# A change to a kernel

A Trainium2 kernel in raw Bass. Each change is traced through the code before it is run; then its result is given, and at the end why.

## The inputs

From the reference program:

~~~python
D_MODEL = 1024
BATCH = 1
SEQ = 256
DEPTH = 2
N_MIXERS = 2
DN_HEADS = 8
DN_HEAD_DIM = 128
DN_DIM = DN_HEADS * DN_HEAD_DIM
DN_CONV = 4
DN_CHUNK = 64
DN_IN = 4 * DN_DIM + 2 * DN_HEADS
MB_HEADS = 8
MB_HEAD_DIM = D_MODEL // MB_HEADS
MB_DIM = MB_HEADS * MB_HEAD_DIM
MB_BLOCK = 256
MB_TOPK = 3
MB_QCHUNK = 16
D_FF = 4 * D_MODEL
RMS_EPS = 1e-6
N_DN_LAYERS = (DEPTH + 1) // 2
N_MB_LAYERS = DEPTH // 2
DEPTH_2 = 1
CHUNK = 64
Q_BLOCK = 128
MEM_LEN = 256
HEAD_DIM = 64
BR_W = 512
N_BRANCH = 4
A_HEADS = BR_W // (2 * HEAD_DIM)
F_HEADS = BR_W // HEAD_DIM
CONV_W = BR_W
CONV_K = 31
SC_W = BR_W
SC_K = 3
IN_COLS = 3 * BR_W + (3 * BR_W + F_HEADS) + 2 * CONV_W + 3 * SC_W
X_HEADS = 4
X_HEAD_DIM = 128
X_W = X_HEADS * X_HEAD_DIM
D_FF_2 = 2816
FFN_K = 3
EPS = 1e-6
_drawn_inputs = setup_inputs
def setup_inputs(seed=0):
    out = dict(first_inputs(seed))
    for name, value in second_inputs(seed + 1).items():
        if name != "x":
            out[name + "_2"] = value
    return out
def setup_inputs(seed=0):
    import zlib
    import numpy as np
    out = dict(_drawn_inputs(seed))
    spreads = {}
    factors = {'dn_out_norm_g': 3.51,
     'b_fgt_2': 33.992,
     'lam_q1_2': 7.963,
     'lam_k1_2': 5.698,
     'lam_k2_2': 5.034,
     'diff_norm_2': 2.888,
     'b_glu_2': 8.0,
     'conv_dw_b_2': 4.078,
     'conv_ln_g_2': 2.929,
     'conv_ln_b_2': 8.0,
     'b_gate_2': 8.0,
     'ffn_dw_b_2': 3.634,
     'mlp_norm_g': 2.805}
    for name, (base, spread) in spreads.items():
        noise = np.random.default_rng([zlib.crc32(name.encode()), seed]).standard_normal(out[name].shape)
        drawn = base * np.exp(spread * noise) if base else spread * noise
        out[name] = __import__('jax').numpy.asarray(drawn.astype(out[name].dtype))
    for name, factor in factors.items():
        out[name] = (out[name] * factor).astype(out[name].dtype)
    return out
~~~

## The kernel

This version passes the check below. Parts that the changes do not touch are left out, as marked.

~~~python
from contextlib import ExitStack
import concourse.bass as bass
from concourse import mybir
F32 = mybir.dt.float32
F32R = mybir.dt.float32r
I32 = mybir.dt.int32
ALU = mybir.AluOpType
ACT = mybir.ActivationFunctionType
AX = mybir.AxisListType.X
P = 128
T = 256
NT = T // P
D = 1024
KT = D // P
RING = 4
RAW = 2
AHEAD = 3
UNIT = 2048
NEG = -1.0e30
EPS = 1e-6
class Mark:
    def __init__(self, sem, value, step=0):
        self.sem, self.value, self.step = sem, value, step
        self.done = (sem, value)
# ... lines 25 to 38 left out
class Use:
    def __init__(self, bank, n, step=0):
        self.bank, self.n, self.step, self.ps = bank, n, step, bank.ps
        self.filled, self.freed = bank.filled, bank.freed
        self.done = (bank.freed, n + 1)
# ... lines 44 to 47 left out
        self.ps, self.filled, self.freed, self.count = ps, filled, freed, 0
# ... lines 49 to 58 left out
    def add(self, k):
        self.n += k
        return k
class Part:
    def __init__(self, pe=None, act=None, dve=None, pool=None, acc=None, ready=None, parts=None,
# ... lines 64 to 66 left out
        self.acc, self.ready, self.parts = acc, ready, parts
        self.uba, self.uss, self.squares, self.on_d, self.y = uba, uss, squares, on_d, y
        self.pe_cum, self.dve_cum, self.uc, self.last = pe_cum, dve_cum, uc, last
        self.pe_turn, self.act_copy, self.ahead, self.rows = pe_turn, act_copy, ahead, rows
class Block:
    def __init__(self, U, use=None, dst=None, tokens=False, scale=1.0, uses=None):
        self.U, self.use, self.dst, self.tokens, self.scale, self.uses = U, use, dst, tokens, scale, uses
class Norm:
    def __init__(self, act_tile, dve_before, dve_after, pool_tile, g, pe=None, act_parts=None, dve_parts=None,
                 parts=None, ready=None, pe_tile=None, act_part=None, dve_part=None, dve_half=None, hi=None):
# ... lines 77 to 79 left out
        self.parts, self.ready = parts, ready
        self.pe_tile, self.act_part, self.dve_part, self.dve_half = pe_tile, act_part, dve_part, dve_half
        self.hi = hi
class Attention:
    def __init__(self, e, scores, max, exp, normalise, turn, turned, values, y_hi, y_lo, diff, ready,
                 squares=None, root=None, scaled=None, turn_y=None):
        self.e, self.diff, self.ready = e, diff, ready
# ... lines 87 to 90 left out
def build(nc, A, out):
    ctx = ExitStack()
    with ctx:
# ... lines 94 to 100 left out
        whi = sb("whi", [P, RING, UNIT], F32R)
        wlo = sb("wlo", [P, RING, UNIT], F32R)
# ... lines 103 to 142 left out
        hi_ready, lo_ready, unit_begun = sem("hi_ready"), sem("lo_ready"), sem("unit_begun")
# ... lines 144 to 154 left out
        norm_kinds = [[Signal(sem(f"{kind}_{what}")) for what in ("sums", "means", "roots")]
                      for kind in ("turned", "product", "in_place")]
# ... lines 157 to 185 left out
        def unit_loop(iterations, srcs):
            assert len(srcs) % RING == 0
# ... lines 188 to 193 left out
        def load(sp, U, src, n=0, i=0):
            s = U % RAW
            if U >= RAW:
                sp.wait_ge(lo_ready, at_unit(U - RAW + 1, n, i))
# ... lines 198 to 201 left out
        def split_hi(act, U, n=0, i=0):
# ... lines 203 to 205 left out
            s = V % RING
            r = V % RAW
            act.wait_ge(raw_in[r], 16 * (V // RAW + 1) + (16 * (n // RAW) * i if n else 0))
            if V >= RING:
                act.wait_ge(unit_begun, at_unit(V - RING + 2, n, i))
            nc.scalar.activation(whi[:, s, :], raw[:, r, :], ACT.Copy).then_inc(hi_ready, 1)
        def split_lo(dve, U, n=0, i=0):
# ... lines 213 to 215 left out
            s = V % RING
            dve.wait_ge(hi_ready, at_unit(V + 1, n, i))
            nc.vector.tensor_tensor(wlo[:, s, :], raw[:, V % RAW, :], f32(whi[:, s, :]),
                                    ALU.subtract).then_inc(lo_ready, 1)
        first_in, first_hi, first_lo = sem("first_in"), Signal(sem("first_hi")).next(), Signal(sem("first_lo")).next()
        FIRST = [slice(0, UNIT // 2), slice(UNIT // 2, UNIT)]
# ... lines 222 to 225 left out
        def first_split_hi(act, half):
            act.wait_ge(raw_in[0] if half else first_in, 16)
            nc.scalar.activation(whi[:, 0, FIRST[half]], raw[:, 0, FIRST[half]], ACT.Copy)\
                .then_inc(hi_ready if half else first_hi.sem, 1)
        def first_split_lo(dve, half):
# ... lines 231 to 234 left out
            nc.vector.tensor_tensor(wlo[:, 0, FIRST[half]], raw[:, 0, FIRST[half]], f32(whi[:, 0, FIRST[half]]),
                                    ALU.subtract).then_inc(lo_ready if half else first_lo.sem, 1)
        def first_product(pe, use, norm):
            xhi, xlo, _ = x_narrow
            wh, wl = wview(whi, 0, KT), wview(wlo, 0, KT)
            pe.wait_ge(use.freed, use.n)
            for half in range(2):
# ... lines 242 to 248 left out
                for f, k in tiles:
                    fs = slice(f * P, (f + 1) * P)
                    ins = pe.matmul(use.ps[:, f * T:(f + 1) * T], wh[:, k, fs], xhi[:, k, :], start=(f == 0 and k == 0),
# ... lines 252 to 254 left out
                if half:
                    pe.wait_ge(lo_ready, 1)
                else:
                    pe.wait_ge(first_lo.sem, first_lo.value)
                for f, k in tiles:
                    fs = slice(f * P, (f + 1) * P)
                    pe.matmul(use.ps[:, f * T:(f + 1) * T], wl[:, k, fs], xhi[:, k, :], start=False, stop=False,
# ... lines 262 to 264 left out
                for f, k in tiles:
                    fs = slice(f * P, (f + 1) * P)
                    ins = pe.matmul(use.ps[:, f * T:(f + 1) * T], wh[:, k, fs], xlo[:, k, :], start=False,
                                    stop=(f == 1 and k == KT - 1), skip_group_check=True)
            ins.then_inc(use.filled, 1)
        def mm3(pe, o, shi, slo, mhi, mlo, first, last, begins_unit=False):
            ins = pe.matmul(o, shi, mhi, start=first, stop=False, skip_group_check=True)
            if begins_unit:
                ins.then_inc(unit_begun, 1)
            pe.matmul(o, shi, mlo, start=False, stop=False, skip_group_check=True)
            return pe.matmul(o, slo, mhi, start=False, stop=last, skip_group_check=True)
# ... lines 276 to 278 left out
        def narrow_product(pe, use):
            xhi, xlo, _ = x_narrow
            for k in range(KT):
                ins = mm3(pe, use.ps[:, 0:T], smh[:, k, :], sml[:, k, :], xhi[:, k, :], xlo[:, k, :], k == 0,
# ... lines 283 to 294 left out
        def wview(w, s, k):
            return w[:, s, :].rearrange("p (k n) -> p k n", k=k)
        def after_norm_product(pe, use, wh, wl, ahi, alo, norm):
            def product(f, k, w, x, start=False, stop=False):
                return pe.matmul(use.ps[:, f * T:(f + 1) * T], w[:, k, f * P:(f + 1) * P], x[:, k, :], start=start,
                                 stop=stop, skip_group_check=True)
            for half in range(2):
# ... lines 302 to 304 left out
                for f, k in tiles:
                    ins = product(f, k, wh, ahi, start=(f == 0 and k == 0))
                    if f == 0 and k == 0:
                        ins.then_inc(unit_begun, 1)
                    product(f, k, wl, ahi)
                for q in (half, 2 + half):
                    pe.wait_ge(norm.parts[q].freed, norm.parts[q].n + 1)
                for f, k in tiles:
                    ins = product(f, k, wh, alo, stop=(f == 1 and k == KT - 1))
            ins.then_inc(use.filled, 1)
        def gemm_features(pe, U, use, ahi, alo, n=0, i=0, kts=KT, wk0=0, begins=True, norm=None):
            s = U % RING
            pe.wait_ge(lo_ready, at_unit(U + 1, n, i))
            if use.n:
                pe.wait_ge(use.freed, use.at(i))
            wh, wl = wview(whi, s, KT), wview(wlo, s, KT)
            if norm:
                after_norm_product(pe, use, wh, wl, ahi, alo, norm)
                return
            for f, k in [(f, k) for f in range(2) for k in range(kts)]:
                fs = slice(f * P, (f + 1) * P)
                ins = mm3(pe, use.ps[:, f * T:(f + 1) * T], wh[:, wk0 + k, fs], wl[:, wk0 + k, fs],
                          ahi[:, k, :], alo[:, k, :], f == 0 and k == 0,
                          f == 1 and k == kts - 1, begins and f == 0 and k == 0)
# ... lines 329 to 331 left out
        def wide_features(pe, U, uses, n=0, i=0, norm=None, between=None):
            s = U % RING
            pe.wait_ge(lo_ready, at_unit(U + 1, n, i))
            wh, wl = wview(whi, s, KT), wview(wlo, s, KT)
            def low_weights(f, k, start):
                return pe.matmul(uses[f].ps[:, 0:T], wl[:, k, f * P:(f + 1) * P], x_wide[0][:, k, :], start=start,
                                 stop=False, skip_group_check=True)
            def high_weights(f, k, stop):
                return pe.matmul(wide_sums(uses[f]), wh[:, k, f * P:(f + 1) * P], x_wide[2][:, :, k, :], start=False,
# ... lines 341 to 360 left out
            else:
                for f in range(2):
# ... lines 363 to 371 left out
                    if between and f == 0:
                        between(pe)
        def copy_low(act, dst, uses, copied, i=0, f=None):
# ... lines 375 to 383 left out
        def add_low(dve, dst, uses, copied, i=0, f=None):
# ... lines 385 to 388 left out
        def features_part(pe, U, use, ahi, alo, first, last):
            s = U % RING
            if first == 0:
                pe.wait_ge(lo_ready, U + 1)
                if use.n:
                    pe.wait_ge(use.freed, use.n)
            wh, wl = wview(whi, s, KT), wview(wlo, s, KT)
            for n in range(first, last):
                f, k = n // KT, n % KT
                fs = slice(f * P, (f + 1) * P)
                ins = mm3(pe, use.ps[:, f * T:(f + 1) * T], wh[:, k, fs], wl[:, k, fs], ahi[:, k, :], alo[:, k, :],
                          n == 0, n == 2 * KT - 1, n == 0)
            if last == 2 * KT:
                ins.then_inc(use.filled, 1)
        def tile_product(pe, U, tok, norm, t, view):
            xhi, xlo, _ = view
            s = U % RING
            if t == 0:
                pe.wait_ge(lo_ready, U + 1)
                if tok.n:
                    pe.wait_ge(tok.freed, tok.n)
            wh, wl = wview(whi, s, KT), wview(wlo, s, KT)
            o, ts = tok.ps[:, t * T:(t + 1) * T], slice(t * P, (t + 1) * P)
            for half in range(2):
                pe.wait_ge(norm.hi[2 * t + half].sem, norm.hi[2 * t + half].value)
                for k in range(4 * half, 4 * half + 4):
                    ins = pe.matmul(o, xhi[:, k, ts], wh[:, k, :], start=(t == 0 and k == 0), stop=False,
                                    skip_group_check=True)
                    if t == 0 and k == 0:
                        ins.then_inc(unit_begun, 1)
                    pe.matmul(o, xhi[:, k, ts], wl[:, k, :], start=False, stop=False, skip_group_check=True)
            for half in range(2):
                part = norm.parts[2 * t + half]
                pe.wait_ge(part.freed, part.n + 1)
                for k in range(4 * half, 4 * half + 4):
                    ins = pe.matmul(o, xlo[:, k, ts], wh[:, k, :], start=False, stop=(t == 1 and k == KT - 1),
                                    skip_group_check=True)
            if t == 1:
                ins.then_inc(tok.filled, 1)
        def act_tokens(act, tok):
            act.wait_ge(tok.filled, tok.n + 1)
            nc.scalar.activation(tok_rows, tok.ps[:, :], ACT.Copy).then_inc(tok.freed, 1)
        def turn_tokens(pe, tok, use):
            pe.wait_ge(tok.freed, tok.n + 1)
            if use.n:
                pe.wait_ge(use.freed, use.n)
            for f in range(2):
                for t in range(NT):
                    ins = pe.transpose(use.ps[:, f * T + t * P:f * T + t * P + P],
                                       tok_rows[:, t * T + f * P:t * T + f * P + P], ident[:, :])
            ins.then_inc(use.filled, 1)
        def turn_tokens_apart(pe, tok, uses):
            pe.wait_ge(tok.freed, tok.n + 1)
            for f in range(2):
                if uses[f].n:
                    pe.wait_ge(uses[f].freed, uses[f].n)
                for t in range(NT):
                    ins = pe.transpose(uses[f].ps[:, t * P:t * P + P],
                                       tok_rows[:, t * T + f * P:t * T + f * P + P], ident[:, :])
                ins.then_inc(uses[f].filled, 1)
        def gemm_tokens(pe, U, use, ahi, alo, between=None):
            s = U % RING
            pe.wait_ge(lo_ready, U + 1)
            if use.n:
                pe.wait_ge(use.freed, use.n)
            wh, wl = wview(whi, s, KT), wview(wlo, s, KT)
            for t in range(NT):
                for k in range(KT):
                    ts = slice(t * P, (t + 1) * P)
                    ins = mm3(pe, use.ps[:, t * T:(t + 1) * T], ahi[:, k, ts], alo[:, k, ts],
                              wh[:, k, :], wl[:, k, :], t == 0 and k == 0, t == 1 and k == KT - 1,
                              t == 0 and k == 0)
                if between and t == 0:
                    between(pe)
            ins.then_inc(use.filled, 1)
        def gemm_rows(pe, U, uses, ahi, alo, first=False, last=False, n=0, i=0):
            s = U % RING
            pe.wait_ge(lo_ready, at_unit(U + 1, n, i))
            wh, wl = wview(whi, s, 2), wview(wlo, s, 2)
            order = [(k, t) for t in range(NT) for k in range(2)] if last else \
                [(k, t) for k in range(2) for t in range(NT)]
            for k, t in order:
                ts = slice(t * P, (t + 1) * P)
                for c in range(2):
                    cs = slice(c * 512, (c + 1) * 512)
                    use = uses[2 * t + c]
                    if first and k == 0 and use.n:
                        pe.wait_ge(use.freed, use.n)
                    ins = mm3(pe, use.ps[:, :], ahi[:, k, ts], alo[:, k, ts], wh[:, k, cs],
                              wl[:, k, cs], first and k == 0, last and k == 1,
# ... lines 479 to 512 stand in the diff
            [A["ffn_dw_2"][0].rearrange("j (k p) -> (j k) p", p=P)[0:128, :]],
            [A["ffn_dw_2"][0].rearrange("j (k p) -> (j k) p", p=P)[128:132, :],
             A["ffn_dw_b_2"][0].rearrange("(k p) -> k p", p=P), A["b_glu_2"][0].rearrange("(k p) -> k p", p=P),
             A["conv_dw_b_2"][0].rearrange("(k p) -> k p", p=P), A["conv_ln_g_2"][0].rearrange("(k p) -> k p", p=P),
             A["conv_ln_b_2"][0].rearrange("(k p) -> k p", p=P), A["sc_w_2"][0].rearrange("j (k p) -> (j k) p", p=P),
             A["diff_norm_2"], A["dn_out_norm_g"]],
            [A["conv_dw_2"][0].rearrange("j (k p) -> (j k) p", p=P)],
        ]
        g_rows = [sum(x.shape[0] for x in g) for g in groups]
        fc = sb("fc", [P, 4 * P])
        convw = fc[:, 0:96].rearrange("p (j k) -> p j k", j=4)
        b_gate = fc[:, 96:128]
        ffn_w = fc[:, 128:260].rearrange("p (j k) -> p j k", j=3)
        ffn_b, b_glu, dw_b, ln_g, ln_b = fc[:, 260:304], fc[:, 304:312], fc[:, 312:316], fc[:, 316:320], fc[:, 320:324]
        sc_w = fc[:, 324:336].rearrange("p (j k) -> p j k", j=3)
        diff_g, dn_gn = fc[:, 336:337], fc[:, 337:338]
        dw_w = fc[:, 384:508].rearrange("p (j k) -> p j k", j=31)
        sml_rows = sb("sml_rows", [P, 288])
        lam_in = sml_rows[:, 0:256]
        bfgt, alog, dtb = sml_rows[:, 256:264], sml_rows[:, 264:272], sml_rows[:, 272:280]
        small = [
            (alog, A["dn_a_log"].broadcast_to((P, 8))),
            (dtb, A["dn_dt_bias"].broadcast_to((P, 8))),
            (bfgt, A["b_fgt_2"].broadcast_to((P, 8))),
            (lam_in[:, 0:64], A["lam_q1_2"].broadcast_to((P, 64))),
            (lam_in[:, 64:128], A["lam_k1_2"].broadcast_to((P, 64))),
            (lam_in[:, 128:192], A["lam_q2_2"].broadcast_to((P, 64))),
            (lam_in[:, 192:256], A["lam_k2_2"].broadcast_to((P, 64))),
        ]
        stage_rows = common[:, 6144:6656].rearrange("p (g n) -> p g n", g=4)
        for g_, group in enumerate(groups):
            r_ = 0
            for src_ in group:
                small.append((stage_rows[r_:r_ + src_.shape[0], g_, :], src_))
                r_ += src_.shape[0]
        x_tile, ba_in, fg_in = [sem("x_in0"), sem("x_in1")], sem("ba_in"), sem("fg_in")
        N_SMALL = len(small)
        def smalls_loaded(eng):
            eng.wait_ge(const_in, 16 * N_SMALL)
        def constants_built(eng):
            eng.wait_ge(consts_built, 1)
        trio = [common[:, 1536 * p_:1536 * (p_ + 1)] for p_ in range(2)]
        lanes = [common[:, 3072 + 384 * x:3072 + 384 * (x + 1)] for x in range(4)]
        conv_u = common[:, 4608:4608 + 4 * 286].rearrange("p (f t) -> p f t", f=4)
        conv_y = common[:, 5752:5752 + 1024].rearrange("p (f t) -> p f t", f=4)
        gate_rows = hhi.rearrange("p a k n -> p (a k n)").rearrange("p (r n) -> p r n", r=8)
        xk = common[:, 7800:7800 + 1024].rearrange("p (f t) -> p f t", f=4)
        xv = common[:, 8824:8824 + 1024].rearrange("p (t n) -> p t n", t=2)
        tok_rows = common[:, 5632:6144]
        norm_x = common[:, 0:2048].rearrange("p (t n) -> p t n", t=2)
        hid_r = common[:, 2048:3072].rearrange("p (b n) -> p b n", b=2)
        hid_q = common[:, 3072:4096].rearrange("p (b n) -> p b n", b=2)
        gains = []
        gain_marks = []
        gain_units = []
        gain_row = sem("gain_row")
        def take_gain(ap):
            gains.append(ap)
            gain_units.append(state["U"])
            return len(gains) - 1
        def load_gain(pool, g, units=0):
            if g < len(gains):
                if units:
                    pool.wait_ge(lo_ready, gain_units[g - 2] + units)
                if g >= 2:
                    pool.wait_ge(gain_marks[g - 2].sem, gain_marks[g - 2].value)
                pool.dma_start(gain[:, g % 2, :], gains[g].broadcast_to((P, D))).then_inc(gain_in[g % 2], 16)
        def gain_loaded(eng, g):
            eng.wait_ge(gain_in[g % 2], 16 * (g // 2 + g % 2))
        def gain_buf(g):
            return gain[:, g % 2, :]
        norm_count = [0]
        class RootMean:
            def __init__(self, kind):
                self.c = 2 * norm_count[0]
                norm_count[0] += 1
                self.ss = kind[0].many(2 * NT)
                self.ms, self.rs = (x.many(NT) for x in kind[1:])
        HALF = [slice(0, 512), slice(512, 1024)]
        def act_squares(act, r, t, k, src, unused):
# ... lines 593 to 667 left out
        def add_rows(uses):
# ... lines 669 to 674 left out
            return Norm(None, dve_tile, None, None, None, ready=lambda t, k: uses[2 * t + k].done)
        def add_normed_rows(uses, g_ap):
# ... lines 677 to 703 left out
            return Norm(act_tile, dve_before, dve_after, lambda pool, t: pool_root(pool, r, t), g,
                        ready=lambda t, k: marks[2 * t + k].done)
        def norm_in_place(src_ready, g_ap):
# ... lines 707 to 721 left out
            return Norm(act_tile, lambda dve, t: dve_mean_square(dve, r, t), dve_after, lambda pool, t: pool_root(pool, r, t), g,
                        ready=lambda t, k: marks[2 * t + k].done)
# ... lines 724 to 737 left out
        def act_hand_over(act, norm, last, kv=None):
# ... lines 739 to 749 left out
        def dve_hand_over(dve, add, norm, last, kv=None):
# ... lines 751 to 773 left out
        def act_hand_over_of_two(act, product, norm, last):
            product.act_tile(act, 0)
            norm.act_tile(act, 0)
            product.act_tile(act, 1)
# ... lines 778 to 783 left out
        def dve_hand_over_of_two(dve, product, norm, last):
            dve_tile_of(dve, 0, product)
            norm.dve_before(dve, 0)
            norm.dve_after(dve, 0)
            product.dve_before(dve, 1)
            product.dve_after(dve, 1)
# ... lines 790 to 802 left out
        def mlp(up, down, norm):
# ... lines 804 to 843 left out
            def pe_f(pe):
# ... lines 845 to 847 left out
                gemm_rows(pe, d0, acc, hhi[:, 0], hlo[:, 0], first=True)
# ... lines 849 to 859 left out
                gemm_rows_by_tile(pe, dl, acc, [(hhi[:, p_], hlo[:, p_]) for p_ in range(2)],
                                  [[x.done] for x in lo_t])
# ... lines 862 to 911 left out
        HALF_ROWS = [slice(0, 64), slice(64, P)]
# ... lines 913 to 924 left out
        def deltanet_in(norm):
# ... lines 926 to 989 left out
            def act_square(act, u):
                act.wait_ge(silus[u].sem, silus[u].value)
                s2 = slice(2 * u, 2 * u + 2)
# ... lines 993 to 1089 left out
            def pool_in(pool):
                for x in (1, 0):
                    cs = slice(16 * x, 16 * x + 16)
                    pool.wait_ge(ust[x].freed, ust[x].n + 1)
                    nc.gpsimd.tensor_tensor(rsq[:, cs], msn[:, cs], mhalf[:, 0:16], ALU.pow).then_inc(roots[x].sem, 1)
# ... lines 1095 to 1101 left out
        def deltanet_chains(proj):
# ... lines 1103 to 1168 left out
            def four_blocks(pe, use, lhs, rhs):
                free(pe, use)
                for hd in range(4):
                    for b, rows in enumerate(HALF_ROWS):
# ... lines 1173 to 1228 left out
            def pe_levels(pe):
# ... lines 1230 to 1241 left out
                first, second = HALF_ROWS
# ... lines 1243 to 1245 left out
                def upper_block(c, hd):
                    ins = pe.matmul(sub(lv[5][c][0], hd, second), bm[c][first, hd, second], xi_[c][first, hd, :],
# ... lines 1248 to 1254 left out
                def lower_block(c, hd):
                    ins = pe.matmul(sub(lv[5][c][1], hd, first), yb_[c][second, hd, :], xt[c][second, hd, second],
# ... lines 1257 to 1361 left out
            def act_levels(act):
                for s in range(6):
                    for c in range(4):
                        use = lv[s][c][0]
                        act.wait_ge(use.filled, use.n + 1)
                        rows = slice(0, P) if s < 5 else HALF_ROWS[1]
# ... lines 1368 to 1531 left out
            def dve_output(dve):
# ... lines 1533 to 1554 left out
                for g in range(2):
                    hs = slice(4 * g, 4 * g + 4)
# ... lines 1557 to 1559 left out
                for g in range(2):
                    hs = slice(4 * g, 4 * g + 4)
# ... lines 1562 to 1571 left out
                for n in range(5):
                    if n < 4:
# ... lines 1574 to 1580 left out
                        h2 = slice(4 * g + 2 * pr, 4 * g + 2 * pr + 2)
# ... lines 1582 to 1597 left out
            def pool_f(pool):
                for g in range(2):
                    hs = slice(4 * g, 4 * g + 4)
# ... lines 1601 to 1605 left out
        def rows_gemm(W, operands, ready, inner=None):
            n_units = len(operands)
# ... lines 1608 to 1610 left out
            def pe_f(pe):
                for k in range(early):
                    for sem_, value in ready[k]:
                        pe.wait_ge(sem_, value)
                    gemm_rows(pe, us[k], acc, *operands[k], first=(k == 0))
                if inner:
                    inner.pe(pe)
                gemm_rows_by_tile(pe, us[early:], acc, operands[early:], ready[early:], first=(early == 0))
            def act_f(act):
                for k, u in enumerate(us[:-1]):
# ... lines 1621 to 1625 left out
            def dve_f(dve):
                for k, u in enumerate(us[:-1]):
# ... lines 1628 to 1637 left out
        def block_product(pe, b, ahi=x_narrow[0], alo=x_narrow[1], norm=None, between=None):
            if b.tokens:
                gemm_tokens(pe, b.U, b.use, ahi, alo, between)
            else:
                gemm_features(pe, b.U, b.use, ahi, alo, norm=norm)
# ... lines 1643 to 1654 left out
        def attend(e, q_use, k_use, v_use, q, k, v, n_lane, kind, slopes=None, ydst=None,
# ... lines 1656 to 1671 left out
            def pe_scores(pe, lanes=range(n_lane)):
# ... lines 1673 to 1676 left out
                for x in lanes:
                    if us[x].n:
                        pe.wait_ge(us[x].freed, us[x].n)
                    for t, (a_, b_) in enumerate(segs):
# ... lines 1681 to 1685 left out
                if extra_scores:
                    for x in range(n_lane):
                        for t, (a_, b_) in enumerate(segs):
                            ins = extra_scores(pe, us[x].ps[:, a_:b_], x, t)
                        ins.then_inc(us[x].filled, 1)
            def dve_max(dve, lanes=range(n_lane)):
                for g_, group in enumerate(lane_groups):
                    if group[0] not in lanes:
                        continue
                    for x in group:
                        dve.wait_ge(us[x].filled, us[x].n + 1)
                        if full:
# ... lines 1698 to 1700 left out
                            continue
# ... lines 1702 to 1705 left out
                    for x in group:
                        if full:
                            continue
                        dve.wait_ge(us[x].freed, us[x].n + 1)
                        for t, (a_, b_) in enumerate(segs):
# ... lines 1711 to 1715 left out
            def act_exp(act, lanes=range(n_lane)):
                for g_, group in enumerate(lane_groups):
                    if group[0] not in lanes:
                        continue
                    act.wait_ge(m_neg[g_].sem, m_neg[g_].value)
                    for x in group:
                        for t, (a_, b_) in enumerate(segs):
# ... lines 1723 to 1730 left out
            def dve_scale(dve, lanes=range(n_lane)):
                for g_, group in enumerate(lane_groups):
                    if group[0] not in lanes:
                        continue
# ... lines 1735 to 1741 left out
                    if kind == "diff":
# ... lines 1743 to 1746 left out
                        for t, (a_, b_) in enumerate(segs):
# ... lines 1748 to 1751 left out
                        for t, (a_, b_) in enumerate(segs):
# ... lines 1753 to 1755 left out
                    else:
                        for x in group:
                            for t, (a_, b_) in enumerate(segs):
# ... lines 1759 to 1774 left out
            def pe_values(pe, lanes=range(n_lane)):
                if v_use:
                    pe.wait_ge(v_use.freed, v_use.n + 1)
                for n, x in enumerate(t_lanes):
                    if x not in lanes:
                        continue
                    pe.wait_ge(ut[x].freed, ut[x].n + 1)
                    if kind == "diff":
# ... lines 1783 to 1791 left out
                        continue
                    if kind == "half":
                        u, pr = uv[x // 2], slice(64 * (x % 2), 64 * (x % 2) + 64)
# ... lines 1795 to 1820 left out
            if kind != "diff":
# ... lines 1822 to 1832 left out
                return Attention(e=e, scores=pe_scores, max=dve_max, exp=act_exp, normalise=dve_scale, turn=pe_turn,
                            turned=act_turn, values=pe_values, y_hi=act_y, y_lo=dve_y,
                            diff=False, ready=[u.done for u in uv])
# ... lines 1836 to 1879 left out
            return Attention(e=e, scores=pe_scores, max=dve_max, exp=act_exp, normalise=dve_scale, turn=pe_turn,
                        turned=act_turn, values=pe_values, squares=act_ss, root=pool_rt, scaled=dve_on,
                        turn_y=pe_on, y_hi=act_y2, y_lo=dve_y2, diff=True, ready=[uy.done])
# ... lines 1883 to 1918 left out
        def moba(norm, WO):
# ... lines 1920 to 1926 left out
            operands = pairs(4)
# ... lines 1928 to 1939 left out
            ready = [a.ready for a in heads]
            last = heads[3]
            def pe_f(pe):
# ... lines 1943 to 1946 left out
                for k in range(2):
                    for sem_, value in ready[k]:
                        pe.wait_ge(sem_, value)
                    gemm_rows(pe, us[k], acc, *operands[k], first=(k == 0))
                    (last.values if k else last.turn)(pe)
                gemm_rows_by_tile(pe, us[2:], acc, operands[2:], ready[2:])
# ... lines 1953 to 1979 left out
            return Part(pe=pe_f, act=act_f, dve=dve_f, acc=acc, last=us[3], ready=ready)
# ... lines 1981 to 2070 left out
        def block2(norm, gates0):
# ... lines 2072 to 2143 left out
            def dve_glu(dve, j):
                b, fs = S[CONV + 2 + j], slice(2 * j, 2 * j + 2)
# ... lines 2146 to 2193 left out
            for item in order:
                norm_bank()
                if isinstance(item, tuple):
# ... lines 2197 to 2200 left out
                    continue
# ... lines 2202 to 2306 left out
            branch_ready = [heads[0].ready + heads[1].ready, heads[2].ready + heads[3].ready,
                            [y_lo.done], [ys_lo.done]]
# ... lines 2309 to 2321 left out
            def dve_branches(dve, e):
                j, b = branch_at[e]
                uses = S[e].uses
                for place, c in enumerate(BRANCHES[b]):
# ... lines 2326 to 2330 left out
                    if p_ == 0:
                        nc.vector.tensor_tensor(macc[j], uses[c].ps[:, :], sg_, ALU.mult).then_inc(uses[c].freed, 1)
                        continue
# ... lines 2334 to 2340 left out
            def pe_f(pe):
                for e, b in enumerate(S):
                    if e in rows_at:
                        j = rows_at[e]
                        pe.wait_ge(lo_m[j].sem, lo_m[j].value)
                        gemm_rows(pe, b.U, acc, hhi[:, j % 2], hlo[:, j % 2], first=(j == 0))
                    elif e in branch_at:
                        j, half = branch_at[e]
                        for c in BRANCHES[half]:
                            n = 2 * half + c
                            if j == 0:
                                for sem_, value in branch_ready[n]:
                                    pe.wait_ge(sem_, value)
                            gemm_features(pe, b.U, b.uses[c], b_moving[0][:, 4 * n:4 * n + 4, :], b_moving[1][:, 4 * n:4 * n + 4, :],
                                          kts=4, wk0=4 * c, begins=(c == BRANCHES[half][0]))
                    else:
                        late = [a for a in heads if a.diff and e == a.e + 3]
                        block_product(pe, b, norm=None if e else norm,
                                      between=(lambda pe: late[0].turn(pe, [2])) if late else None)
# ... lines 2360 to 2375 left out
                gemm_rows_by_tile(pe, last_rows, acc, [(hhi[:, p_], hlo[:, p_]) for p_ in range(2)],
                                  [[x.done] for x in lo_m[2:]])
            def act_f(act):
                for e, b in enumerate(S):
# ... lines 2380 to 2414 left out
            def dve_f(dve):
                for e, b in enumerate(S):
# ... lines 2417 to 2477 left out
        def cross_attention(norm, kv):
# ... lines 2479 to 2525 left out
            return Part(pe=pe_f, act=act_f, dve=dve_f, ready=[[r] for r in a.ready], ahead=pe_ahead)
        def conv_mlp(norm):
# ... lines 2528 to 2641 left out
            def pe_last(pe):
                wide_features(pe, z.us[0], z.uses[0])
                sl_ = z.us[1] % RING
                pe.wait_ge(lo_ready, z.us[1] + 1)
                wh, wl = wview(whi, sl_, KT), wview(wlo, sl_, KT)
                for f in range(2):
                    if z_uses[f].n:
                        pe.wait_ge(z_uses[f].freed, z_uses[f].n)
                    fs = slice(f * P, (f + 1) * P)
                    for k in range(KT):
                        ins = mm3(pe, z_part(z_uses[f].ps, f), wh[:, k, fs], wl[:, k, fs], x_wide[0][:, k, :],
# ... lines 2653 to 2692 left out
            def pe_f(pe):
                tile_product(pe, b0.us[0], tok, norm, 1, x_wide)
                wide_features(pe, b0.us[1], b0.uses[1], between=lambda pe: turn_tokens_apart(pe, tok, b0.uses[0]))
                pe_block(pe, b1)
                pe.wait_ge(b0.lo.sem, b0.lo.value)
                gemm_rows(pe, d0, acc, hhi[:, 0], hlo[:, 0], first=True)
# ... lines 2699 to 2716 left out
                gemm_rows_by_tile(pe, [td[-1], dl], acc, [(hhi[:, q], hlo[:, q]) for q in qs],
                                  [[(prev[0], prev[1] + tail - 1)], []], late=z_lo)
# ... lines 2719 to 2792 left out
        def pool_load_memory(pool):
            done = chains_dn.on_d[1]
            pool.wait_ge(done.sem, done.value)
# ... lines 2796 to 2811 left out
        def pool_between_blocks(pool):
            for sem_, value in block1.ready[-1]:
                pool.wait_ge(sem_, value)
# ... lines 2815 to 2834 left out
        out_dn = rows_gemm(A["dn_w_out"][0], chains_dn.parts,
                           [[chains_dn.y[k // 2][k % 2].done] for k in range(4)], norm_mem)
        kv0 = memory_block(0, norm_mem)
        add_dn = add_rows(out_dn.acc)
        norm_mlp0 = transposed_norm([h[:, t, :] for t in range(NT)], A["mlp_norm_g"][0:1], add_dn.ready, *x_wide[:2])
# ... lines 2840 to 2842 left out
        norm_mb = transposed_norm([h[:, t, :] for t in range(NT)], A["mix_norm_g"][1:2], add_mlp0.ready, *x_narrow[:2])
        block1 = moba(norm_mb, A["mb_w_out"][0])
        add_mb = add_rows(block1.acc)
        norm_mlp1 = transposed_norm([h[:, t, :] for t in range(NT)], A["mlp_norm_g"][1:2], add_mb.ready, *x_wide[:2])
# ... lines 2847 to 2849 left out
        norm_final = norm_in_place(add_mlp1.ready, A["final_norm_g"].rearrange("(a n) -> a n", a=1))
        norm_mix = transposed_norm([h[:, t, :] for t in range(NT)], A["norm_mix_pre_2"], norm_final.ready, *x_narrow[:2])
# ... lines 2852 to 2855 left out
        norm_cross = transposed_norm([h[:, t, :] for t in range(NT)], A["norm_x_pre_2"], add_mix.ready, *x_narrow[:2])
        cross = cross_attention(norm_cross, kv3)
        out_cross = rows_gemm(A["w_xo_2"][0], pairs(2), cross.ready)
        add_cross = add_normed_rows(out_cross.acc, A["norm_x_post_2"])
        norm_ffn = transposed_norm([h[:, t, :] for t in range(NT)], A["norm_ffn_pre_2"], add_cross.ready, *x_wide[:2])
# ... lines 2861 to 2865 left out
        def _(sp):
# ... lines 2867 to 2869 left out
            for n, item in enumerate(stream):
# ... lines 2871 to 2877 left out
                else:
                    _, U, iterations, srcs = item
                    with sp.Fori(0, iterations) as i:
                        for k, src in enumerate(srcs):
                            load(sp, U + k, src(i), len(srcs), i)
            o_r = out[0].rearrange("(t p) n -> p t n", p=P)
            for t in range(NT):
                for k in range(2):
                    sp.wait_ge(*out_rows.ready(t, k))
# ... lines 2887 to 3096 left out
~~~

## The check

Each version is built for the chip and then run in the instruction-level simulator with its race detector on. The run must end, and the outputs must be finite and agree with the reference within bounds. A version can fail by a data race, a semaphore race, a deadlock, NaN or inf, wrong values, a read of memory that it has not written, or a refusal by the build. The simulator fills memory that was never written with NaN and refuses most reads of bytes that still belong to an earlier tile.

## Change 1, to the kernel above

~~~diff
--- before.py
+++ after.py
@@ -479,34 +479,41 @@
                               k == 0 and t == 0 and c == 0)
                     if last and k == 1:
                         ins.then_inc(use.filled, 1)
-        def gemm_rows_by_tile(pe, Us, uses, operands, ready, first=False, between=None, late=None):
-            for t in range(NT):
-                ts = slice(t * P, (t + 1) * P)
-                for n, U in enumerate(Us):
-                    s = U % RING
-                    wh, wl = wview(whi, s, 2), wview(wlo, s, 2)
-                    ahi, alo = operands[n]
-                    if t == 0:
-                        pe.wait_ge(lo_ready, U + 1)
-                        for sem_, value in ready[n]:
-                            pe.wait_ge(sem_, value)
+        def gemm_rows_by_tile(pe, Us, uses, operands, ready, first=False, late=None):
+            last = len(Us) - 1
+            started = set()
+            def product(t, n, k, c):
+                s = Us[n] % RING
+                wh, wl = wview(whi, s, 2), wview(wlo, s, 2)
+                ahi, alo = operands[n]
+                ts, cs, use = slice(t * P, (t + 1) * P), slice(c * 512, (c + 1) * 512), uses[2 * t + c]
+                fresh = first and (t, c) not in started
+                if fresh and use.n:
+                    pe.wait_ge(use.freed, use.n)
+                started.add((t, c))
+                begins = k == 0 and (t, c) == ((1, 1) if n else (0, 0))
+                done = n == last and k == 1
+                ins = mm3(pe, use.ps[:, :], ahi[:, k, ts], alo[:, k, ts], wh[:, k, cs], wl[:, k, cs], fresh, done, begins)
+                if done:
+                    ins.then_inc(use.filled, 1)
+            for n, U in enumerate(Us):
+                pe.wait_ge(lo_ready, U + 1)
+                for sem_, value in ready[n]:
+                    pe.wait_ge(sem_, value)
+                if n < last:
                     for k in range(2):
-                        if late and t == 0 and n == len(Us) - 1:
+                        for c in range(2):
+                            product(0, n, k, c)
+                    continue
+                for c in range(2):
+                    for k in range(2):
+                        if late and c == 0:
                             pe.wait_ge(late[k].sem, late[k].value)
-                        for c in range(2):
-                            cs = slice(c * 512, (c + 1) * 512)
-                            use = uses[2 * t + c]
-                            fresh = first and n == 0 and k == 0
-                            done = n == len(Us) - 1 and k == 1
-                            if fresh and use.n:
-                                pe.wait_ge(use.freed, use.n)
-                            begins = k == 0 and c == 0 and t == (1 if n else 0)
-                            ins = mm3(pe, use.ps[:, :], ahi[:, k, ts], alo[:, k, ts], wh[:, k, cs], wl[:, k, cs],
-                                      fresh, done, begins)
-                            if done:
-                                ins.then_inc(use.filled, 1)
-                if between and t == 0:
-                    between(pe)
+                        product(0, n, k, c)
+            for c in range(2):
+                for n in range(len(Us)):
+                    for k in range(2):
+                        product(1, n, k, c)
         nss, nms, nrs = sb("nss", [P, 48]), sb("nms", [P, 24]), sb("nrs", [P, 24])
         groups = [
             [A["dn_conv_w"][0].rearrange("j (k p) -> (j k) p", p=P), A["b_gate_2"][0].rearrange("(k p) -> k p", p=P)],
~~~

### Trace

1. The diff has one hunk, rewriting `gemm_rows_by_tile`.
 - Signature: `between` is dropped; `first` and `late` stay.
 - New state: `last`, the set `started`, and an inner `product(t, n, k, c)` that issues one `mm3` into `uses[2 * t + c]`.
 - `fresh` now comes from `started`; `begins` moves from `c == 0` at tile 1 to `(1, 1)` for n > 0; `done` is still `n == last and k == 1`.
 - First pass, tile 0: units in order, k outside c for n < last, and c outside k for n = last. The `lo_ready`, `ready[n]` and `late[k]` waits are all here.
 - Second pass, tile 1: c outside n outside k.
 - Touched: slots of `whi`/`wlo`, the stationary operands, four accumulator banks, `unit_begun`, `use.filled`, `use.freed`. No allocation changes.

2. Signature. Does a caller still pass `between`? The printed calls are in `mlp` (no keyword), `rows_gemm` (`first=(early == 0)`), `moba` (none), `block2` (none) and `conv_mlp` (`late=z_lo`). None passes it. The other `between=` uses go to `wide_features`, `block_product` and `gemm_tokens`, which keep theirs. No printed call fails.

3. Coverage. Take `Us = [u0, u1]`, last = 1.
 - Pass one, n = 0: (k, c) = (0,0), (0,1), (1,0), (1,1) on tile 0, then `continue`.
 - n = 1: (c, k) = (0,0), (0,1), (1,0), (1,1) on tile 0.
 - Pass two, c = 0: n0k0, n0k1, n1k0, n1k1; then the same for c = 1.
 That is 16 products, the same set as before. With three units only the middle trip repeats the `n < last` form, and the total is 24. With one unit, n = 0 is already last: four products on tile 0 and four on tile 1. For any given bank the order is n, then k, as in the old loops, so even the order of the fp32 additions inside a bank is unchanged.

4. Start flags. Could a second `start` clear a bank holding a partial sum? `fresh = first and (t, c) not in started`, and `started.add((t, c))` follows at once. For each (t, c) the first visit is n = 0, k = 0: (0,0) and (0,1) in pass one, (1,0) and (1,1) in pass two. The same instruction per bank was fresh before. The Trainium skill states that a `first_mm` matmul clears the bits of the whole 2 KiB bank in the quadrants it writes. Each output here is `use.ps[:, :]`, 512 fp32 columns from `cs`, so a bank belongs to one (t, c), and the clear for (1,1), now issued after (1,0) is complete, cannot touch (1,0). When `first` is false no bank is started, and the accumulation from earlier `gemm_rows` goes on.

5. The `freed` wait. `if fresh and use.n: pe.wait_ge(use.freed, use.n)` still precedes the first write of each bank. For bank (1,1) it now follows all of (1,0)'s products. Could that close a cycle? The wait is for the previous tenant of that bank, and it stood before the begin of n = 1 in the old order too (n0k0c1 came before n1k0c0). What PE announces before that wait is at least what it announced before; (1,0)'s `filled` has been added. No new cycle forms.

6. `filled`. `done` holds at n = last, k = 1: once per (t, c). In pass one bank (0,0) gets it after n1k1c0, and bank (0,1) four instruction groups later; in pass two bank (1,0) gets it after c = 0, then (1,1). Four banks, one increment each. The increment is on the return value of `mm3`, its third matmul, so it follows the bank's last write. With one unit, (0,0) is done at its k = 1, also its last.

7. `unit_begun`. The condition is `k == 0 and (t, c) == ((1, 1) if n else (0, 0))`. For n = 0 it fires at product(0,0,0,0); for n > 0 at product(1,n,0,1). One increment per unit, so the running count is unchanged. The consumer is `act.wait_ge(unit_begun, at_unit(V - RING + 2, n, i))`, before `whi` slot V % 4 is written. With u0 = 20, unit 24 reuses slot 0 and waits for 22, the begin of unit 21. Is every read of slot 0 over by then? Unit 20's last reads are product(1,0,0,1) and product(1,0,1,1); the next product is (1,1,0,1), which carries the increment on its first matmul. The skill says matmuls start and complete in program order and an engine-attached update fires on completion, so all reads of unit 20 have finished. Had the increment stayed at (1,0), unit 20 would still be read at c = 1; the move to (1,1) closes exactly that. For three units, n = 2's begin follows n1's last product in the same c = 1 sweep. The last unit's slot is released by the next unit's begin, later on PE. `wlo` is covered too: `split_lo` waits for `hi_ready`, which waits for this count.

8. Can the later begin starve PE? Pass one waits `lo_ready >= U + 1` for every unit before any begin but n = 0's. For consecutive units u0 + j, `split_hi` needs `unit_begun >= u0 + j - 2`; n = 0's begin brings the count to u0 + 1, enough for j up to 3. The old tile 0 had the same waits against the same count. In pass two PE waits on no weight or operand semaphore, so ACT being held longer for a later unit cannot hold PE here; only step 5's bank wait remains.

9. Operand waits. Are all operands waited for before pass two? `ready[n]` is waited in pass one for every n, including last. `late[k]` is waited at n = last, c = 0: k = 0 waits `late[0]`, k = 1 waits `late[1]`, and c = 1 comes afterwards. Tile 1 reads the same k halves later on the same queue. The number of waits is unchanged, and no tile-1 read precedes them.

10. Bank collisions. Bank (1,0) can now be read by DVE or ACT while PE still writes (1,1). Is that the same bank? No: each use is a full 2 KiB bank, and the skill states that different banks run clean. Tile 0's banks were already read while tile 1 was written.

11. Earlier consumers. Bank (1,0) being filled sooner lets `uses[2].done` come while PE still reads every unit's operands for c = 1; formerly only the last unit's k = 1 remained. Could a consumer overwrite an operand? `add_rows` gives `ready` as `uses[2 * t + k].done`, and the sum goes on to a norm. The normalised tile needs the mean over all 1024 columns, hence (1,1) as well. Behind `add_rows`, what half (1,0) alone triggers is the residual half and its squares; the destinations of those are in lines left out (593 to 703). Tile 0's norm already writes its own buffers during all of tile 1's reads in the passing code, so buffers shared by both tiles are proven apart from the operands. A tile-1-only scratch overlapping an operand would be needed for a race, and no printed line shows one.

12. Legality and names. `product` uses the same operand slices as the old call; `begins` and `done` are Python booleans. `late[k]` uses the loop's k. Nothing new is read that was not written.

13. Forecast: a pass. The riskiest point is the reuse of a weight slot while c = 1 still reads it; the `(1, 1)` in `begins`, with in-order matmul completion, closes it. The residual risk is an unseen writer released early by bank (1,0).

Verdict before the run: it passes the check (chance of passing: 91 in 100).

### Result

The version passed the check. It also gave the right result on a Trainium2 chip.

## Why change 1 passed

A near version failed with a data race:

~~~text
RaceCondition: Single-core race (core 0)
WRITE(whi) without proper synchronization with prior op READ(whi) which is PE instruction #1478, but this WRITE is only synchronized with PE instructions through #1470.
Prior Instruction I-6533 :  PE Matmult out=[dt.float32@bank7_set:[[512, 128], [1, 512]]] in=[dt.float32r@whi_set+4608:[[8192, 128], [1, 512]], dt.float32r@xparts_set+2176:[[4112, 128], [1, 128]]] start_tensor_calc=False stop_tensor_calc=False tile_size=(128, 128) tile_position=(0, 0) 
[cut]
~~~

From that version to this one:

~~~diff
--- before.py
+++ after.py
@@ -480,7 +480,7 @@
                     if last and k == 1:
                         ins.then_inc(use.filled, 1)
-        def gemm_rows_by_tile(pe, Us, uses, operands, ready, first=False, between=None, late=None):
+        def gemm_rows_by_tile(pe, Us, uses, operands, ready, first=False, late=None):
             last = len(Us) - 1
-            started, begun = set(), set()
+            started = set()
             def product(t, n, k, c):
                 s = Us[n] % RING
@@ -492,7 +492,5 @@
                     pe.wait_ge(use.freed, use.n)
                 started.add((t, c))
-                begins = n not in begun and t == (1 if n else 0)
-                if begins:
-                    begun.add(n)
+                begins = k == 0 and (t, c) == ((1, 1) if n else (0, 0))
                 done = n == last and k == 1
                 ins = mm3(pe, use.ps[:, :], ahi[:, k, ts], alo[:, k, ts], wh[:, k, cs], wl[:, k, cs], fresh, done, begins)
@@ -513,6 +511,4 @@
                             pe.wait_ge(late[k].sem, late[k].value)
                         product(0, n, k, c)
-            if between:
-                between(pe)
             for c in range(2):
                 for n in range(len(Us)):
~~~

The place most likely to break is the release of a `whi` slot. `split_hi` writes unit V's slot after `unit_begun` reaches `V - RING + 2`, that is, after the unit following the slot's previous tenant has begun. So a unit may begin only when every read of the unit before it is over.

With two units, pass two issues tile 1 as c = 0: n0k0, n0k1, n1k0, n1k1, then c = 1 likewise. The line `begins = k == 0 and (t, c) == ((1, 1) if n else (0, 0))` puts unit n = 1's increment on its first c = 1 product, behind n0's last reads. The Trainium skill says that matmuls complete in program order, so the increment covers those reads.

The near version had `begins = n not in begun and t == (1 if n else 0)`, which fires at (1, 0), while n0 is still to be read for c = 1. Its message fits: the `whi` write is synchronized with PE only through #1470, yet PE #1478 reads `whi_set+4608` into bank7. The offset 4608 is slot 2 (2 × 2048) plus 512, the second column half, k = 0. That the unsynchronized write is the `split_hi` activation is likely; the message does not name its instruction.

The trace in hindsight. The forecast was right. Step 7 decided it: it named both the `(1, 1)` begin and the race that a begin at (1, 0) would leave, which the near version's message shows. Step 9's count of waits holds: `pe.wait_ge(late[k].sem, late[k].value)` now stands under `c == 0` inside the c and k loops and is met once per k, two in all, as before. Step 6 has a wrong count: for the last unit in pass one the products run (c, k) = (0,0), (0,1), (1,0), (1,1), so bank (0,1) gets its `filled` two `mm3` groups after bank (0,0), not four. Nothing else in the trace rests on that number. Step 11 rested on left-out lines for the destinations of the residual half and its squares; the passing run settles that doubt for the simulator, and the chip gave the right result. Step 8's assumption of consecutive units is likewise settled only by the run.

To carry over. When a loop that reads ring slots is reordered, check that the increment that frees a slot is issued after the last read of that slot in the new order, not merely after the first pass over it.
